# A change to a kernel

A Trainium2 kernel in raw Bass. Each change is traced through the code before it is run; then its result is given, and at the end why.

## The inputs

From the reference program:

~~~python
D_MODEL = 1024
BATCH = 1
SEQ = 512
DEPTH = 4
N_MIXERS = 3
N_HEADS = 16
HEAD_DIM = 64
Q_DIM = N_HEADS * HEAD_DIM
N_KV_HEADS = 4
GQA_GROUP = N_HEADS // N_KV_HEADS
WINDOW = 128
BLOCK = 128
GMLP_WIDTH = D_MODEL
GMLP_CHUNK = 128
GMLP_GROUPS = 8
GMLP_GROUP_DIM = GMLP_WIDTH // GMLP_GROUPS
KV_RANK = 128
IDX_HEADS = 8
IDX_DIM = 64
TOPK_MAX = 256
REL_BUCKETS = 32
REL_MAX_DIST = 128
D_FF = 2816
CONV_WIDTH = 3
EPS = 1e-6
SWA_IN = (N_HEADS + 2 * N_KV_HEADS) * HEAD_DIM
DSA_SPLITS = (Q_DIM, Q_DIM + KV_RANK, Q_DIM + KV_RANK + IDX_HEADS * IDX_DIM, Q_DIM + KV_RANK + IDX_HEADS * IDX_DIM + IDX_DIM)
DSA_IN = DSA_SPLITS[3] + IDX_HEADS
kernel_name = 'hybrid_swa_gmlp_dsa_convffn'
~~~

The reference program's inputs, by name, type and shape:

~~~text
x: float32 [1, 512, 1024]
rel_bias: float32 [32, 16]
l0_norm_pre_mix: float32 [1024]
l0_norm_post_mix: float32 [1024]
l0_attn_w_in: float32 [1024, 1536]
l0_attn_sinks: float32 [16]
l0_attn_w_out: float32 [1024, 1024]
l0_norm_pre_ffn: float32 [1024]
l0_norm_post_ffn: float32 [1024]
l0_ffn_w_up: float32 [1024, 5632]
l0_ffn_conv_w: float32 [3, 5632]
l0_ffn_conv_b: float32 [5632]
l0_ffn_w_down: float32 [2816, 1024]
l1_norm_pre_mix: float32 [1024]
l1_norm_post_mix: float32 [1024]
l1_gmlp_w_in: float32 [1024, 2048]
l1_gmlp_ln_g: float32 [1024]
l1_gmlp_ln_b: float32 [1024]
l1_gmlp_w_s: float32 [8, 128, 128]
l1_gmlp_b_s: float32 [8, 128]
l1_gmlp_w_out: float32 [1024, 1024]
l1_norm_pre_ffn: float32 [1024]
l1_norm_post_ffn: float32 [1024]
l1_ffn_w_up: float32 [1024, 5632]
l1_ffn_conv_w: float32 [3, 5632]
l1_ffn_conv_b: float32 [5632]
l1_ffn_w_down: float32 [2816, 1024]
l2_norm_pre_mix: float32 [1024]
l2_norm_post_mix: float32 [1024]
l2_dsa_w_in: float32 [1024, 1736]
l2_dsa_kv_norm: float32 [128]
l2_dsa_kidx_norm: float32 [64]
l2_dsa_w_uk: float32 [128, 16, 64]
l2_dsa_w_uv: float32 [128, 16, 64]
l2_dsa_w_out: float32 [1024, 1024]
l2_norm_pre_ffn: float32 [1024]
l2_norm_post_ffn: float32 [1024]
l2_ffn_w_up: float32 [1024, 5632]
l2_ffn_conv_w: float32 [3, 5632]
l2_ffn_conv_b: float32 [5632]
l2_ffn_w_down: float32 [2816, 1024]
l3_norm_pre_mix: float32 [1024]
l3_norm_post_mix: float32 [1024]
l3_attn_w_in: float32 [1024, 1536]
l3_attn_sinks: float32 [16]
l3_attn_w_out: float32 [1024, 1024]
l3_norm_pre_ffn: float32 [1024]
l3_norm_post_ffn: float32 [1024]
l3_ffn_w_up: float32 [1024, 5632]
l3_ffn_conv_w: float32 [3, 5632]
l3_ffn_conv_b: float32 [5632]
l3_ffn_w_down: float32 [2816, 1024]
~~~

## The kernel

This version passes the check below. Parts that the changes do not touch are left out, as marked.

~~~python
import math
from contextlib import ExitStack
import numpy as np
import concourse.bass as bass
from concourse import mybir
P = 128
D = 1024
SEQ = 512
DEPTH = 4
KT = D // P
TT = SEQ // P
HEADS = 16
HD = 64
KV_HEADS = 4
PAIRS = HEADS // 2
FF = 2816
FFT = FF // P
GROUPS = 8
IDX_HEADS = 8
TOPK = 128
BUCKETS = 32
MAX_DIST = 128
EPS = 1e-6
RING = 4
RAW = 2
AHEAD = RING
KINDS = [i % 3 for i in range(DEPTH)]
IN_SLABS = {0: 12, 1: 16, 2: 16}
OUT_SLABS = D // P
UP_SLABS = 2 * FFT
LAYER_SLABS = [IN_SLABS[k] + OUT_SLABS + UP_SLABS + FFT for k in KINDS]
BASE = [sum(LAYER_SLABS[:i]) for i in range(DEPTH)]
SLABS = sum(LAYER_SLABS)
UNITS = PAIRS * TT
ATT = {0: 0, 2: 1, 3: 2}
MASKED = -1.0e30
FUTURE = -1.0e38
TAKEN = -3.0e38
REV = 384
def bucket_rows():
    dist = np.maximum(255 - np.arange(REV), 0)
    exact = BUCKETS // 2
    df = np.maximum(dist, 1).astype(np.float32)
    large = exact + (np.log(df / np.float32(exact)) / np.float32(math.log(MAX_DIST / exact))
                     * np.float32(BUCKETS - exact)).astype(np.int32)
    bucket = np.where(dist < exact, dist, np.minimum(large, BUCKETS - 1))
    return (np.arange(BUCKETS)[:, None] == bucket[None, :]).astype(np.float32)
def build(nc, slabs, x_in, gains, conv, sinks, rel_bias, onehot, wsT, ln_g, ln_b, b_s, kv_g, kidx_g, out):
    f32, f32r, bf16 = mybir.dt.float32, mybir.dt.float32r, mybir.dt.bfloat16
    ALU = mybir.AluOpType
    ACT = mybir.ActivationFunctionType
    AX = mybir.AxisListType
    bias_dram = nc.dram_tensor("bias_dram", [P, HEADS, 2 * P], f32, kind="Internal").ap()
    bias_rows = nc.dram_tensor("bias_rows", [HEADS, REV], f32, kind="Internal").ap()
    with ExitStack() as ctx:
        def sb(name, shape, dt=f32):
            return ctx.enter_context(nc.sbuf_tensor(name, shape, dt))
        def sem(name):
            return ctx.enter_context(nc.semaphore(name))
# ... lines 60 to 68 left out
        vbuf = sb("vbuf", [P, TT, D])
        work = sb("work", [P, 4, D])
        bias = sb("bias", [P, HEADS, 2 * P])
        g_post = sb("g_post", [P, D])
        g_pre = sb("g_pre", [P, D])
        conv_sb = sb("conv_sb", [P, DEPTH, UP_SLABS, 4])
        q_stage = sb("q_stage", [P, TT, 2, P])
        halves = sb("halves", [P, 2, P])
# ... lines 77 to 87 left out
        rt = sb("rt", [P, 16])
        rinv = sb("rinv", [P, 16])
        mx = sb("mx", [P, TT, 2])
        negm = sb("negm", [P, TT, 2])
# ... lines 92 to 101 left out
        ps = ctx.enter_context(nc.psum_tensor("ps", [P, 8, SEQ], f32))
# ... lines 103 to 119 left out
        nsink_made = sem("nsink_made")
        m_done = sem("m_done")
        squared = sem("squared")
        post_rt = sem("post_rt")
# ... lines 124 to 126 left out
        pre_rt = sem("pre_rt")
        pre_r = sem("pre_r")
        xn_made = sem("xn_made")
        xn_T = sem("xn_T")
        h_hi_made = sem("h_hi_made")
# ... lines 132 to 166 left out
        u_ev = sem("u_ev")
        mix_done = sem("mix_done")
        mix_b = sem("mix_b")
        mix_u = sem("mix_u")
        ix_ss = sem("ix_ss")
        ix_ms = sem("ix_ms")
        ix_rt = sem("ix_rt")
        ix_r = sem("ix_r")
        ix_n = sem("ix_n")
        ix_T = sem("ix_T")
        c_hi_made = sem("c_hi_made")
        c_made = sem("c_made")
        qi_ev = sem("qi_ev")
        isc_mm = sem("isc_mm")
        isc_relu = sem("isc_relu")
        isc_sum = sem("isc_sum")
        isc_causal = sem("isc_causal")
        kvp_mm = sem("kvp_mm")
        kvp_ev = sem("kvp_ev")
        top_max = sem("top_max")
        top_rep = sem("top_rep")
        mask_made = sem("mask_made")
        out_done = sem("out_done")
        K_AT, Q_AT, QI_AT, SC_AT, KI_AT = 8, 16, 0, 4, 7
        WS = act[:, 8:10, :].rearrange("p a (g t) -> p (a g) t", t=P)
        LNG = act[:, 10:12, :]
        LNB = act[:, 12:14, :]
        BS = act[:, 14:16, :].rearrange("p a (g t) -> p (a g) t", t=P)
        U_AT = 16
        EXTRA = 5
        BOUNDARY = [0] + [n for b, k in zip(BASE, KINDS)
                          for n in (b + IN_SLABS[k] + OUT_SLABS, b + IN_SLABS[k] + OUT_SLABS + UP_SLABS + FFT)]
        AFTER_POOL = {n: n + AHEAD for n in BOUNDARY}
        for L in ATT:
            if KINDS[L] == 2:
                AFTER_POOL[BASE[L]] = BASE[L] + 6
                AFTER_POOL[BASE[L] + 10] = BASE[L] + 20
        def input_places(c, tiles):
            if c >= tiles - 4:
                return h_hi[:, c - tiles + 4, :], h_lo[:, c - tiles + 4, :]
            return a_hi[:, c % 2, :], a_lo[:, c % 2, :]
        def two(ap):
            return ap.rearrange("p (a b) -> p a b", a=2)
        def toks(t):
            return slice(t * P, (t + 1) * P)
        def lagged(i, j, lag):
            j -= lag
            if j < 0:
                if isinstance(i, int) and i == 0:
                    return None
                return i - 1, j + 2 * TT
            return i, j
        def unit_no(a, i, j):
            return 2 * TT * i + (UNITS * a + j)
        def keys(kind, b):
            return list(range(b + 1)) if kind == 2 else [t for t in (b - 1, b) if t >= 0]
        def score_banks(kind, par):
            if kind == 0:
                return two(ps[:, 2 * par, :])
            return ps[:, 2 * par:2 * par + 2, :]
        def unit_places(b):
            return [(work[:, row, off:off + 2 * keys_] if b != 1 else g_pre[:, more:more + 2 * keys_])
                    .rearrange("p (e c) -> p e c", e=2)
                    for row, more in (((0, 0), (2, SEQ)) if b == 3 else ((1, 0), (3, SEQ)))
                    for off, keys_ in [(6 * P if b == 0 else 0, (b + 1) * P)]]
        def out_bank(kind, par):
            return 2 * par + 1 if kind == 0 else 6
        def outT_bank(kind, j):
            return 6 + j // TT if kind == 0 else 7
        BODIES = PAIRS // 2
        LAGS = {0: (3, 4, 6, 2, 6, 4), 2: (4, 5, 6, 3, 6, 4)}
        block = ctx.enter_context(nc.Block())
        @block.sync
        def _(sp):
            def load_x(t):
                sp.dma_start(x[:, t, :], x_in[0, toks(t), :]).then_inc(x_loaded[t], 16)
            load_x(0)
            load_x(1)
            sp.dma_start(g_pre[:, :], gains[0].partition_broadcast(P)).then_inc(gains_in, 16)
            for r in range(RAW):
                sp.dma_start(raw[:, r, :], slabs[r]).then_inc(raw_in[r], 16)
                load_x(RAW + r)
            sp.dma_start(rb_sb[:, :], rel_bias).then_inc(rows_in, 16)
            sp.dma_start(act[0:BUCKETS, 0, 0:REV], onehot).then_inc(rows_in, 16)
            sp.dma_start(conv_sb[:, :, :, :], conv).then_inc(consts_in, 16)
            for s in range(2):
                sp.dma_start(sink_sb[:, s, :], sinks[s].partition_broadcast(P)).then_inc(consts_in, 16)
            sp.dma_start(kv_gain[:, :], kv_g.partition_broadcast(P)).then_inc(consts_in, 16)
            sp.dma_start(kidx_gain[:, :], kidx_g.partition_broadcast(P)).then_inc(consts_in, 16)
            with sp.Fori(1, SLABS // RAW) as i:
                for r in range(RAW):
                    sp.wait_ge(lo_made, RAW * i + (r - RAW + 1))
                    sp.dma_start(raw[:, r, :], slabs[RAW * i + r]).then_inc(raw_in[r], 16)
            sp.wait_ge(out_done, 16 * TT)
        @block.gpsimd
        def _(pool):
            pool.memset(ident[:, :], 0.0).then_inc(consts_made, 1)
            pool.memset(ident16[:, :], 0.0).then_inc(consts_made, 1)
            pool.memset(eps[:, :], EPS).then_inc(consts_made, 1)
            pool.wait_ge(consts_made, 3)
            for m in (ident, ident16):
                pool.affine_select(out=m[:, :], in_=m[:, :], compare_op=ALU.not_equal, fill=1.0, base=0,
                                   pattern=[[-1, P]], channel_multiplier=1).then_inc(consts_made, 1)
            def mask_bias(a, kind):
                pool.wait_ge(bias_in, 16 * (a + 1))
                cur = bias[:, :, P:2 * P]
                pool.affine_select(out=cur, in_=cur, compare_op=ALU.is_ge, fill=MASKED, base=0,
                                   pattern=[[0, HEADS], [-1, P]], channel_multiplier=1).then_inc(bias_ready, 1)
                prev = bias[:, :, 0:P]
                if kind == 0:
                    pool.wait_ge(bias_ready, BIAS_READY[a] - 1)
                    pool.affine_select(out=prev, in_=prev, compare_op=ALU.is_gt, fill=MASKED, base=0,
                                       pattern=[[0, HEADS], [1, P]], channel_multiplier=-1).then_inc(bias_ready, 1)
            def stage_queries(a):
                pool.wait_ge(halves_made, 1)
                pool.wait_ge(q_ev, PAIRS * (a + 1))
                def body(i, first):
                    for j in range(2 * TT):
                        b = j % TT
                        if not (first and j < TT):
                            pool.wait_ge(s_done, unit_no(a, i, j) - TT + 1)
                        pool.wait_ge(halves_made, 1)
                        pool.tensor_tensor(q_stage[:, b, :, :],
                                           act[:, 2 * i + (Q_AT + j // TT), toks(b)].unsqueeze(1).to_broadcast([P, 2, P]),
                                           halves[:, :, :], ALU.mult).then_inc(q_staged, 1)
                body(0, True)
                with pool.Fori(1, BODIES) as i:
                    body(i, False)
            def split_lo(n, end):
                if n > 0:
                    pool.wait_ge(lo_made, n)
                for c in range(n, end):
                    pool.wait_ge(hi_made, c + 1)
                    pool.tensor_tensor(w_lo[:, c % RING, :], raw[:, c % RAW, :], w_hi[:, c % RING, :].bitcast(f32),
                                       ALU.subtract).then_inc(lo_made, 1)
            split_lo(0, AFTER_POOL[0])
            for L, kind in enumerate(KINDS):
                if kind == 1:
                    pool.wait_ge(layer_in, 64)
                    pool.affine_select(out=WS, in_=WS, compare_op=ALU.is_ge, fill=0.0, base=0,
                                       pattern=[[0, GROUPS], [1, P]], channel_multiplier=-1).then_inc(ws_masked, 1)
                else:
                    mask_bias(ATT[L], kind)
                if kind == 2:
                    for b in range(1, TT):
                        pool.wait_ge(isc_sum, IDX_HEADS * b)
                        last = act[:, SC_AT + b - 1, toks(b)]
                        pool.affine_select(out=last, in_=last, compare_op=ALU.is_ge, fill=FUTURE, base=0,
                                           pattern=[[-1, P]], channel_multiplier=1).then_inc(isc_causal, 1)
                    split_lo(BASE[L] + 10, AFTER_POOL[BASE[L] + 10])
                if kind != 1:
                    stage_queries(ATT[L])
                for n in BOUNDARY[2 * L + 1:2 * L + 3]:
                    if n < SLABS:
                        split_lo(n, AFTER_POOL[n])
        @block.scalar
        def _(sc):
            squares = [0]
            def split_hi(c, i=0):
                if isinstance(i, int) and c + 4 * i >= SLABS:
                    return
                sc.wait_ge(raw_in[c % RAW], 32 * i + 16 * (c // RAW + 1))
                if not (isinstance(i, int) and c + 4 * i < RING):
                    sc.wait_ge(w_used, 4 * i + (c - RING + 1))
                sc.activation(w_hi[:, c % RING, :], raw[:, c % RAW, :], ACT.Copy).then_inc(hi_made, 1)
            def load_gains(k, post=True, pre=True):
                if k > 0 and post:
                    sc.wait_ge(xn_made, TT * k)
                    sc.dma_start(g_post[:, :], gains[2 * k - 1].partition_broadcast(P)).then_inc(gains_in, 16)
                if k < 2 * DEPTH and pre:
                    sc.dma_start(g_pre[:, :], gains[2 * k].partition_broadcast(P)).then_inc(gains_in, 16)
            def make_bias(part):
                if part == 0:
                    sc.wait_ge(rows_sb, 1)
                    sc.dma_start(bias_rows, act[0:HEADS, 1, 0:REV]).then_inc(rows_out, 16)
                elif part == 1:
                    sc.wait_ge(rows_out, 16)
                    rows = bass.AP(bias_rows.tensor, P - 1, [[REV, HEADS], [-1, P], [1, 2 * P]])
                    sc.dma_start(bias_dram.rearrange("q h s -> h q s"), rows).then_inc(rows_out, 16)
                else:
                    sc.wait_ge(rows_out, 32)
                    load_bias()
            def load_bias():
                sc.dma_start(bias[:, :, :], bias_dram).then_inc(bias_in, 16)
            def norms(k, n):
                post, pre = k > 0, k < 2 * DEPTH
                def root(places, source, column, done):
                    if squares[0]:
                        sc.wait_ge(squared, squares[0])
                    sc.activation(places, source, ACT.Square, accum_out=ss[:, column:column + 1]).then_inc(squared, 1)
                    squares[0] += 1
                    sc.wait_ge(squared, squares[0])
                    sc.activation(rt[:, column:column + 1], ss[:, column:column + 1], ACT.Sqrt,
                                  bias=eps[:, 0:1], scale=1.0 / D).then_inc(done, 1)
                def root_post(t):
                    if t < TT - 1:
                        sc.wait_ge(m_done, (TT - 1) * (k - 1) + t + 1)
                    else:
                        sc.wait_ge(w_used, n)
                    root(two(work[:, 1, :]), ps[:, 2 * t:2 * t + 2, :], t, post_rt)
                def root_pre(t):
                    if post:
                        sc.wait_ge(x_new, TT * (k - 1) + t + 1)
                    else:
                        sc.wait_ge(x_loaded[t], 16)
                    root(work[:, 1, :], x[:, t, :], 4 + t, pre_rt)
                def hi(t):
                    sc.wait_ge(xn_T, TT * k + t + 1)
                    sc.activation(h_hi[:, :, toks(t)], ps[:, 2 * t:2 * t + 2, :].rearrange(
                        "p a (k t) -> p (a k) t", t=P), ACT.Copy).then_inc(h_hi_made, 1)
                def store(t):
                    sc.wait_ge(x_new, TT * (k - 1) + t + 1)
                    sc.dma_start(out[0, toks(t), :], x[:, t, :]).then_inc(out_done, 16)
                if not post:
                    order = (root_pre, 0), (root_pre, 1), (split_hi, n), (hi, 0), (split_hi, n + 1), (hi, 1), \
                            (root_pre, 2), (split_hi, n + 2), (root_pre, 3), (hi, 2), (split_hi, n + 3), (hi, 3)
                elif pre:
                    order = (root_post, 0), (root_pre, 0), (root_post, 1), (root_post, 2), (root_pre, 1), (hi, 0), \
                            (split_hi, n), (split_hi, n + 1), (root_pre, 2), (hi, 1), (root_post, 3), (hi, 2), \
                            (split_hi, n + 2), (root_pre, 3), (split_hi, n + 3), (hi, 3)
                else:
                    order = (root_post, 0), (root_post, 1), (store, 0), (root_post, 2), (store, 1), (root_post, 3), \
                            (store, 2), (store, 3)
                for stage, number in order:
                    stage(number)
            def down(n0, tiles, ready, r0, first=False):
                def a_part(c, i=0):
                    sc.wait_ge(ready, 4 * i + (r0 + c + 1))
                    if c < tiles - 4 and not (isinstance(i, int) and 4 * i + c < 2):
                        sc.wait_ge(w_used, 4 * i + (n0 + c - 1))
                    sc.wait_ge(consts_in, 16 * EXTRA)
                    sc.activation(input_places(c, tiles)[0], act[:, 4 * i + c, :], ACT.Copy).then_inc(a_hi_made, 1)
                if first:
                    a_part(0)
                    a_part(1)
                    return
                loops = (tiles - 5) // 4
                if loops:
                    with sc.Fori(0, loops) as i:
                        for j in range(4):
                            a_part(j + 2, i)
                            split_hi(n0 + j + AHEAD, i)
                for c in range(4 * loops, tiles - 4):
                    a_part(c + 2)
                    split_hi(n0 + c + AHEAD)
                a_part(tiles - 2)
                a_part(tiles - 1)
            def attention(L):
                a, kind = ATT[L], KINDS[L]
                def evac_pT(i, j):
                    u, b = unit_no(a, i, j), j % TT
                    pT = unit_places(b)[1]
                    w = len(keys(kind, b)) * P
                    sc.wait_ge(pT_done, u + 1)
                    if not (isinstance(i, int) and i == 0 and j < TT):
                        sc.wait_ge(o_done, u - TT + 1)
                    sc.activation(pT[:, :, 0:w], ps[:, 4:6, 0:w], ACT.Copy).then_inc(pT_ev, 1)
                def exps(i, j):
                    u, b = unit_no(a, i, j), j % TT
                    scores = unit_places(b)[0]
                    w = len(keys(kind, b)) * P
                    sc.wait_ge(sm_ready, u + 1)
                    for e in range(2):
                        s = scores[:, e, 0:w]
                        last = sc.activation(s, s, ACT.Exp, bias=negm[:, b, e:e + 1],
                                             accum_out=den[:, b, e:e + 1])
                    if kind == 0:
                        last = sc.activation(es[:, b, :], es_in[:, b, :], ACT.Exp)
                    last.then_inc(p_made, 1)
                def evac_oT(i, j):
                    u = unit_no(a, i, j)
                    sc.wait_ge(oT_done, u + 1)
                    sc.wait_ge(consts_in, 16 * EXTRA)
                    sc.activation(act[:, 2 * i + j // TT, :], ps[:, outT_bank(kind, j), :], ACT.Copy).then_inc(oT_ev, 1)
                pT_lag, oT_lag = LAGS[kind][3:5]
                def step(i, j, fresh=True):
                    if (v := lagged(i, j, oT_lag)) and v[1] % TT == TT - 1 and (fresh or j < oT_lag):
                        evac_oT(*v)
                    if (v := lagged(i, j, pT_lag)) and (fresh or j < pT_lag):
                        evac_pT(*v)
                    if fresh:
                        exps(i, j)
# ... lines 449 to 456 left out
            def swa_in(L):
                n, a = BASE[L], ATT[L]
                for c in range(4):
                    split_hi(n + c + AHEAD)
                for m in range(PAIRS):
                    sc.wait_ge(w_used, n + 4 + m + 1)
                    sc.activation(act[:, Q_AT + m, :], ps[:, 4 + m % 4, :], ACT.Copy, scale=HD ** -0.5).then_inc(q_ev, 1)
                    split_hi(n + 4 + m + AHEAD)
                    if L == 0 and m < 3:
                        make_bias(m)
# ... lines 467 to 483 left out
            def dsa_in(L):
# ... lines 485 to 487 left out
                for t in range(TT):
                    sc.activation(work[:, 1, toks(t)], pin[:, t, 0:P], ACT.Square, accum_out=ss[:, 8 + t:9 + t])
                for t in range(TT):
                    last = sc.activation(work[:, 1, SEQ + HD * t:SEQ + HD * t + HD], pin[:, t, P:P + HD], ACT.Square,
                                         accum_out=ss[:, 12 + t:13 + t])
                last.then_inc(ix_ss, 1)
# ... lines 494 to 504 left out
                for r in range((TT - 1) * IDX_HEADS):
                    w = (r // IDX_HEADS + 2) * P
                    sc.wait_ge(isc_mm, r + 1)
                    if r >= 2:
                        sc.wait_ge(isc_sum, r - 1)
                    sc.activation(work[:, 1, SEQ * (r % 2):SEQ * (r % 2) + w], ps[:, 4 + r % 4, 0:w],
                                  ACT.Relu).then_inc(isc_relu, 1)
                for o in range(16):
# ... lines 513 to 524 left out
            def ffn_up(L, n0):
                def pair(c, i=0):
                    par = c % 2
                    n = 4 * i + (n0 + 2 * c)
                    for e in range(2):
# ... lines 530 to 533 left out
                        t = 4 * i + (2 * c + e)
                        sc.activation(work[:, par, e * SEQ:(e + 1) * SEQ], ps[:, 2 * par + e, :], ACT.Identity,
                                      bias=conv_sb[:, L, t, 3:4], scale=conv_sb[:, L, t, 2:3]).then_inc(tap2, 1)
                    split_hi(n0 + 2 * c + AHEAD, i)
                    sc.wait_ge(tap0, 4 * i + (UP_SLABS * L + 2 * c + 1))
                    sc.activation(work[:, par, 0:SEQ], work[:, par, 0:SEQ], ACT.Silu).then_inc(silu_done, 1)
                    split_hi(n0 + 2 * c + 1 + AHEAD, i)
                for c in range(2):
# ... lines 542 to 552 left out
            for L, kind in enumerate(KINDS):
# ... lines 554 to 562 left out
                else:
# ... lines 564 to 566 left out
                    attention(L)
                    load_gains(2 * L + 1, post=False)
                    ready, r0 = oT_ev, PAIRS * ATT[L]
                n1 = n0 + IN_SLABS[kind]
# ... lines 571 to 576 left out
                norms(2 * L + 2, n2 + UP_SLABS + FFT)
                if L + 1 < DEPTH:
                    load_gains(2 * L + 3, pre=KINDS[L + 1] == 1)
        @block.vector
        def _(ve):
            def split_lo(c, i=0):
                if isinstance(i, int) and c + 4 * i >= SLABS:
                    return
                if c in AFTER_POOL.values() and isinstance(i, int) and i == 0:
                    ve.wait_ge(lo_made, c)
                ve.wait_ge(hi_made, 4 * i + (c + 1))
                ve.tensor_tensor(w_lo[:, c % RING, :], raw[:, c % RAW, :], w_hi[:, c % RING, :].bitcast(f32),
                                 ALU.subtract).then_inc(lo_made, 1)
            def norms(k, n):
                post, pre = k > 0, k < 2 * DEPTH
                p0, q0 = TT * (k - 1), TT * k
                if k == 0:
                    ve.wait_ge(gains_in, 16)
                else:
                    ve.wait_ge(gains_in, 32 * k + (16 if pre else 0))
                def y(t):
                    ve.wait_ge(post_rt, p0 + t + 1)
                    ve.reciprocal(rinv[:, t:t + 1], rt[:, t:t + 1]).then_inc(post_r, 1)
                    if t > 0:
                        ve.wait_ge(x_new, p0 + t)
                    ve.wait_ge(post_r, p0 + t + 1)
                    ve.scalar_tensor_tensor(two(work[:, 0, :]), ps[:, 2 * t:2 * t + 2, :], rinv[:, t:t + 1],
                                            two(g_post[:, :]), ALU.mult, ALU.mult).then_inc(post_y, 1)
                def add(t):
                    ve.wait_ge(post_y, p0 + t + 1)
                    ve.tensor_tensor(x[:, t, :], x[:, t, :], work[:, 0, :], ALU.add).then_inc(x_new, 1)
                def norm(t):
                    ve.wait_ge(pre_rt, q0 + t + 1)
                    ve.reciprocal(rinv[:, 4 + t:5 + t], rt[:, 4 + t:5 + t]).then_inc(pre_r, 1)
                    if t >= 2:
                        ve.wait_ge(xn_T, q0 + t - 1)
                    ve.wait_ge(pre_r, q0 + t + 1)
                    ve.scalar_tensor_tensor(work[:, 2 + t % 2, :], x[:, t, :], rinv[:, 4 + t:5 + t], g_pre[:, :],
                                            ALU.mult, ALU.mult).then_inc(xn_made, 1)
                def lo(t):
                    ve.wait_ge(h_hi_made, q0 + t + 1)
                    ve.tensor_tensor(h_lo[:, :, toks(t)], ps[:, 2 * t:2 * t + 2, :].rearrange(
                        "p a (k t) -> p (a k) t", t=P), h_hi[:, :, toks(t)].bitcast(f32), ALU.subtract).then_inc(h_made, 1)
                if not post:
                    order = (norm, 0), (norm, 1), (lo, 0), (lo, 1), (norm, 2), (norm, 3), (lo, 2), (lo, 3)
                elif pre:
                    order = (y, 0), (add, 0), (norm, 0), (y, 1), (add, 1), (y, 2), (norm, 1), (add, 2), (lo, 0), \
                            (norm, 2), (lo, 1), (y, 3), (add, 3), (norm, 3), (lo, 2), (lo, 3)
                else:
                    order = [(stage, t) for t in range(TT) for stage in (y, add)]
                for stage, t in order:
                    stage(t)
            def down(n0, tiles, a0, first=False):
                def a_part(c, i=0):
                    hi, lo = input_places(c, tiles)
                    ve.wait_ge(a_hi_made, 4 * i + (a0 + c + 1))
                    ve.tensor_tensor(lo, act[:, 4 * i + c, :], hi.bitcast(f32), ALU.subtract).then_inc(a_made, 1)
                if first:
                    a_part(0)
                    a_part(1)
                    return
                loops = (tiles - 5) // 4
                if loops:
                    with ve.Fori(0, loops) as i:
                        for j in range(4):
                            a_part(j + 2, i)
                            split_lo(n0 + j + AHEAD, i)
                for c in range(4 * loops, tiles - 4):
                    a_part(c + 2)
                    split_lo(n0 + c + AHEAD)
                a_part(tiles - 2)
                a_part(tiles - 1)
            def attention(L):
                a, kind = ATT[L], KINDS[L]
                def add_bias(i, j):
                    u, b, par = unit_no(a, i, j), j % TT, j % 2
                    w = len(keys(kind, b)) * P
# ... lines 654 to 661 left out
                    last = ve.tensor_tensor(s[:, :, tail:w], score_banks(kind, par)[:, :, tail:w],
                                            bias[:, bass.ds(h, 2), 2 * P - near:2 * P], ALU.add)
                    if tail:
                        last = ve.tensor_tensor(s[:, :, 0:tail], score_banks(kind, par)[:, :, 0:tail],
                                                bias[:, bass.ds(h, 2), 0:1].to_broadcast([P, 2, tail]), ALU.add)
                    last.then_inc(s_added, 1)
                def maxima(i, j):
                    u, b = unit_no(a, i, j), j % TT
                    w = len(keys(kind, b)) * P
                    ve.wait_ge(s_added, u + 1)
                    ve.tensor_reduce(mx[:, b, :], unit_places(b)[0][:, :, 0:w], AX.X, ALU.max).then_inc(s_max, 1)
                def negated(i, j):
                    u, b, h, w0 = unit_no(a, i, j), j % TT, 4 * i + 2 * (j // TT), a // 2
                    ve.wait_ge(s_max, u + 1)
                    if kind == 0:
                        ve.wait_ge(nsink_made, 1)
                        ve.scalar_tensor_tensor(negm[:, b, :], mx[:, b, :], -1.0, nsink[:, w0, bass.ds(h, 2)],
                                                ALU.mult, ALU.min).then_inc(negm_made, 1)
                    else:
                        ve.tensor_scalar(negm[:, b, :], mx[:, b, :], -1.0, None, ALU.mult).then_inc(sm_ready, 1)
                def sink_in(i, j):
                    b, h, w0 = j % TT, 4 * i + 2 * (j // TT), a // 2
                    ve.wait_ge(negm_made, unit_no(w0, i, j) + 1)
                    ve.tensor_tensor(es_in[:, b, :], negm[:, b, :], sink_sb[:, w0, bass.ds(h, 2)],
                                     ALU.add).then_inc(sm_ready, 1)
                def total(i, j):
                    u, b = unit_no(a, i, j), j % TT
                    ve.wait_ge(p_made, u + 1)
                    ve.tensor_tensor(dsum[:, b, :], den[:, b, :], es[:, b, :], ALU.add).then_inc(dsum_made, 1)
                def reciprocals(i, j):
                    u, b = unit_no(a, i, j), j % TT
                    if kind == 0:
                        ve.wait_ge(dsum_made, unit_no(a // 2, i, j) + 1)
                    else:
                        ve.wait_ge(p_made, u + 1)
                    if not (isinstance(i, int) and i == 0 and j < TT):
                        ve.wait_ge(o_ev, u - TT + 1)
                    of = dsum if kind == 0 else den
                    ve.reciprocal(rden[:, b, :], of[:, b, :]).then_inc(rden_made, 1)
                def evac_o(i, j):
                    u, b, par = unit_no(a, i, j), j % TT, j % 2
                    ve.wait_ge(o_done, u + 1)
                    ve.wait_ge(rden_made, u + 1)
                    if not (isinstance(i, int) and i == 0 and j < 2):
                        ve.wait_ge(oT_done, u - 1)
                    ve.tensor_tensor(o_sb[:, par, :].rearrange("p (e d) -> p e d", e=2),
                                     ps[:, out_bank(kind, par), 0:P].rearrange("p (e d) -> p e d", e=2),
                                     rden[:, b, :].unsqueeze(2).to_broadcast([P, 2, HD]), ALU.mult).then_inc(o_ev, 1)
                o_lag = LAGS[kind][5]
                def step(i, j, fresh=True):
# ... lines 712 to 737 left out
            def swa_in(L):
# ... lines 739 to 749 left out
                if L == 0:
                    ve.wait_ge(rows_mm, 1)
                    ve.tensor_copy(act[0:HEADS, 1, 0:REV], ps[0:HEADS, 7, 0:REV]).then_inc(rows_sb, 1)
                    ve.wait_ge(consts_in, 16 * EXTRA)
                    ve.tensor_scalar(nsink[:, :, :], sink_sb[:, :, :], -1.0, None, ALU.mult).then_inc(nsink_made, 1)
                split_lo(n + 2 + AHEAD)
                split_lo(n + 3 + AHEAD)
                for m in range(PAIRS):
                    split_lo(n + 4 + m + AHEAD)
            def gmlp_in(L):
# ... lines 760 to 772 left out
                ve.wait_ge(bn2, 1)
                ve.tensor_scalar(ms[:, 8:8 + TT], bnag[:, :, 1], 1.0, EPS, ALU.mult, ALU.add).then_inc(bn_ms, 1)
                for g in range(4):
                    split_lo(n + 8 + g + AHEAD)
                ve.wait_ge(bn_rt, 1)
                ve.reciprocal(rinv[:, 8:8 + TT], rt[:, 8:8 + TT]).then_inc(bn_r, 1)
                ve.wait_ge(bn_r, 1)
                for t in range(TT):
                    ve.tensor_scalar(vbuf[:, t, :], vbuf[:, t, :], bnag[:, t, 0:1], rinv[:, 8 + t:9 + t],
                                     ALU.subtract, ALU.mult).then_inc(ln1, 1)
                ve.wait_ge(layer_in, 64)
                for t in range(TT):
                    ve.wait_ge(ln1, t + 1)
                    ve.tensor_tensor(two(vbuf[:, t, :]), two(vbuf[:, t, :]), LNG, ALU.mult).then_inc(ln2, 1)
                for t in range(TT):
                    ve.wait_ge(ln2, t + 1)
                    ve.tensor_tensor(two(vbuf[:, t, :]), two(vbuf[:, t, :]), LNB, ALU.add).then_inc(ln_done, 1)
                split_lo(n + 12 + AHEAD)
                split_lo(n + 13 + AHEAD)
                for g in range(GROUPS):
                    tmp = work[:, 0, SEQ * (g % 2):SEQ * (g % 2) + SEQ]
                    ve.wait_ge(mix_done, g + 1)
                    ve.tensor_tensor(tmp.rearrange("p (n t) -> p n t", t=P),
                                     ps[:, 4 + g % 4, :].rearrange("p (n t) -> p n t", t=P),
                                     BS[:, g:g + 1, :].to_broadcast([P, TT, P]), ALU.add).then_inc(mix_b, 1)
                    ve.wait_ge(mix_b, g + 1)
                    ve.wait_ge(u_ev, g + 1)
                    ve.tensor_tensor(act[:, g, :], tmp, act[:, U_AT + g, :], ALU.mult).then_inc(mix_u, 1)
                    if g in (1, 3):
                        split_lo(n + 14 + g // 2 + AHEAD)
                    if g == 3:
                        down(n + IN_SLABS[1], OUT_SLABS, 30 * L, first=True)
            def dsa_in(L):
# ... lines 806 to 810 left out
                ve.tensor_scalar(ms[:, 8:12], ss[:, 8:12], 1.0 / P, EPS, ALU.mult, ALU.add)
                ve.tensor_scalar(ms[:, 12:16], ss[:, 12:16], 1.0 / HD, EPS, ALU.mult, ALU.add).then_inc(ix_ms, 1)
                ve.tensor_scalar(wi[:, :, :], pin[:, :, P + HD:P + HD + IDX_HEADS],
                                 IDX_HEADS ** -0.5 * HD ** -0.5, None, ALU.mult)
                ve.wait_ge(ix_rt, 1)
                ve.reciprocal(rinv[:, 8:16], rt[:, 8:16]).then_inc(ix_r, 1)
                ve.wait_ge(ix_r, 1)
                for t in range(TT):
                    ve.scalar_tensor_tensor(cn[:, t, :], pin[:, t, 0:P], rinv[:, 8 + t:9 + t], kv_gain[:, :],
                                            ALU.mult, ALU.mult)
                for t in range(TT):
                    for e in range(2):
                        last = ve.scalar_tensor_tensor(kn[:, t, HD * e:HD * e + HD], pin[:, t, P:P + HD],
                                                       rinv[:, 12 + t:13 + t], kidx_gain[:, :], ALU.mult, ALU.mult)
                last.then_inc(ix_n, 1)
                for c in range(2, 4):
# ... lines 827 to 833 left out
                for r in range((TT - 1) * IDX_HEADS):
                    b, h = r // IDX_HEADS + 1, r % IDX_HEADS
                    w = (b + 1) * P
                    score, relu = act[:, SC_AT + b - 1, 0:w], work[:, 1, SEQ * (r % 2):SEQ * (r % 2) + w]
                    ve.wait_ge(isc_relu, r + 1)
                    if h == 0:
                        ve.tensor_scalar(score, relu, wi[:, b, 0:1], None, ALU.mult).then_inc(isc_sum, 1)
                    else:
                        ve.wait_ge(isc_sum, r)
                        ve.scalar_tensor_tensor(score, relu, wi[:, b, h:h + 1], score, ALU.mult, ALU.add)\
                          .then_inc(isc_sum, 1)
                ve.wait_ge(isc_causal, TT - 1)
# ... lines 846 to 855 left out
                for b in range(1, TT):
                    ve.wait_ge(top_rep, (rounds - 1) * (TT - 1) + b)
                    ve.tensor_scalar(mask[:, b - 1, 0:(b + 1) * P], act[:, SC_AT + b - 1, 0:(b + 1) * P],
                                     0.5 * (FUTURE + TAKEN), MASKED, ALU.is_gt, ALU.mult).then_inc(mask_made, 1)
            def ffn_up(L, n0):
                def pair(c, i=0):
                    par = c % 2
                    u0 = 4 * i + (UP_SLABS * L + 2 * c)
                    for tap, done, before, sh in ((1, tap1, tap2, 1), (0, tap0, tap1, 2)):
                        for e in range(2):
                            y = work[:, par, e * SEQ + sh:(e + 1) * SEQ]
                            t = 4 * i + (2 * c + e)
                            ve.wait_ge(before, u0 + e + 1)
                            ve.scalar_tensor_tensor(y, ps[:, 2 * par + e, 0:SEQ - sh], conv_sb[:, L, t, tap:tap + 1], y,
                                                    ALU.mult, ALU.add).then_inc(done, 1)
                    split_lo(n0 + 2 * c + AHEAD, i)
                    ve.wait_ge(silu_done, 2 * i + (FFT * L + c + 1))
                    ve.wait_ge(tap0, u0 + 2)
                    ve.tensor_tensor(act[:, 2 * i + c, :], work[:, par, 0:SEQ], work[:, par, SEQ:D],
                                     ALU.mult).then_inc(gated, 1)
                    split_lo(n0 + 2 * c + 1 + AHEAD, i)
                for c in range(2):
# ... lines 878 to 903 left out
        def _(pe):
            def forward(c, i, bank):
                s = c % RING
                pe.wait_ge(lo_made, 4 * i + (c + 1))
                for k in range(KT):
                    hi, lo = w_hi[:, s, k * P:(k + 1) * P], w_lo[:, s, k * P:(k + 1) * P]
                    pe.matmul(ps[:, bank, :], hi, h_hi[:, k, :], start=k == 0, stop=False)
                    pe.matmul(ps[:, bank, :], hi, h_lo[:, k, :], start=False, stop=False)
                    last = pe.matmul(ps[:, bank, :], lo, h_hi[:, k, :], start=False, stop=k == KT - 1)
                last.then_inc(w_used, 1)
            def forward_half(n, bank, half):
                s, two_tiles = n % RING, slice(half * 2 * P, (half + 1) * 2 * P)
                for k in range(KT):
                    hi, lo = w_hi[:, s, k * P:(k + 1) * P], w_lo[:, s, k * P:(k + 1) * P]
                    o = ps[:, bank, two_tiles]
                    pe.matmul(o, hi, h_hi[:, k, two_tiles], start=k == 0, stop=False)
                    pe.matmul(o, hi, h_lo[:, k, two_tiles], start=False, stop=False)
                    last = pe.matmul(o, lo, h_hi[:, k, two_tiles], start=False, stop=k == KT - 1)
                if half:
                    last.then_inc(w_used, 1)
            def forward_pair_tile(n, bank, t):
                s = n % RING
                o = ps[:, bank + t // 2, 256 * (t % 2):256 * (t % 2) + 256]
                for k in range(KT):
                    hi, lo = h_hi[:, k, toks(t)], h_lo[:, k, toks(t)]
                    whi, wlo = w_hi[:, s:s + 2, k * P:(k + 1) * P], w_lo[:, s:s + 2, k * P:(k + 1) * P]
                    pe.matmul(o, hi, whi, start=k == 0, stop=False)
                    pe.matmul(o, hi, wlo, start=False, stop=False)
                    last = pe.matmul(o, lo, whi, start=False, stop=k == KT - 1)
                if t == TT - 1:
                    last.then_inc(w_used, 2)
            def forward_pair(n, bank):
                pe.wait_ge(lo_made, n + 2)
                for t in range(TT):
                    forward_pair_tile(n, bank, t)
            def transposes(k, t):
                pe.wait_ge(xn_made, TT * k + t + 1)
                for q in range(KT):
                    last = pe.transpose(ps[:, 2 * t + q // 4, (q % 4) * P:(q % 4 + 1) * P],
                                        work[:, 2 + t % 2, q * P:(q + 1) * P], ident[:, :])
                last.then_inc(xn_T, 1)
            def down(n0, tiles, a0, free, k):
                def block_of(c, i, t, first=False):
                    s = (n0 + c) % RING
                    hi, lo = (part[:, toks(t)] for part in input_places(c, tiles))
                    for a, w, begin, end in ((hi, w_hi, first, False), (hi, w_lo, False, False),
                                             (lo, w_hi, False, c == tiles - 1)):
                        for half in range(2):
                            last = pe.matmul(ps[:, 2 * t + half, :], a, w[:, s, half * SEQ:(half + 1) * SEQ],
                                             start=begin, stop=end)
                    return last
                def arrived(c, i=0):
                    pe.wait_ge(a_made, 4 * i + (a0 + c + 1))
                    pe.wait_ge(lo_made, 4 * i + (n0 + c + 1))
                def tile(c, i=0):
                    arrived(c, i)
                    first = isinstance(i, int) and c + 4 * i == 0
                    for t in ([t for t in range(TT) if t not in free] + list(free) if first else range(TT)):
                        if first and t in free:
                            pe.wait_ge(*free[t])
                        last = block_of(c, i, t, first=first)
                    last.then_inc(w_used, 1)
                for c in range(4):
                    tile(c)
                loops = (tiles - 8) // 4
                if loops > 0:
                    with pe.Fori(1, 1 + loops) as i:
                        for c in range(4):
                            tile(c, i)
                for c in range(4 + 4 * loops, tiles - 4):
                    tile(c)
                for t in range(TT):
                    for c in range(tiles - 4, tiles):
                        if t == 0:
                            arrived(c)
                        last = block_of(c, 0, t)
                        if t == TT - 1:
                            last.then_inc(w_used, 1)
                        if t == TT - 1 and c == tiles - 2 and k < 2 * DEPTH:
                            transposes(k, 1)
                    if t < TT - 1:
                        last.then_inc(m_done, 1)
                    if t == 2 and k < 2 * DEPTH:
                        transposes(k, 0)
            def norms_and(k, n, kinds):
                def part(g, half):
                    for e in range(2):
                        if (k, g, half, e) == (0, 0, 0, 1):
                            transposes(k, 2)
                        if half == 0 and (e or kinds[g]):
                            pe.wait_ge(lo_made, n + 2 * g + 2)
                        elif half == 0:
                            pe.wait_ge(lo_made, n + 2 * g + 1)
                        if kinds[g]:
                            forward_pair_tile(n + 2 * g, 2 * g, 2 * half + e)
                        else:
                            forward_half(n + 2 * g + e, 2 * g + e, half)
                if k == 0:
                    transposes(k, 0)
                    transposes(k, 1)
                else:
                    transposes(k, 2)
                pe.wait_ge(h_made, TT * k + 2)
                part(0, 0)
                transposes(k, 3)
                part(1, 0)
                pe.wait_ge(h_made, TT * k + 4)
                part(0, 1)
                part(1, 1)
            def attention(L):
                a, kind = ATT[L], KINDS[L]
                kv_there = (mask_made, TT - 1) if kind == 2 else (kv_ready, a // 2 + 1)
# ... lines 1016 to 1031 left out
                def transposes(i, j):
                    u, b = unit_no(a, i, j), j % TT
                    probs = unit_places(b)[0]
                    pe.wait_ge(p_made, u + 1)
                    if not (isinstance(i, int) and i == 0 and j < 1):
                        pe.wait_ge(pT_ev, u)
                    for e in range(2):
                        for t in range(len(keys(kind, b))):
                            last = pe.transpose(ps[:, 4 + e, toks(t)], probs[:, e, toks(t)], ident[:, :])
                    last.then_inc(pT_done, 1)
                def values(i, j):
                    u, b, par = unit_no(a, i, j), j % TT, j % 2
                    pT = unit_places(b)[1]
                    tiles = keys(kind, b)
                    pe.wait_ge(pT_ev, u + 1)
                    turns = 2 if kind == 0 else 1
# ... lines 1048 to 1050 left out
                    for e in range(2):
                        col = HD * i if kind == 0 else 4 * HD * i + HD * (2 * (j // TT) + e)
                        for q, t in enumerate(tiles):
                            last = pe.matmul(ps[:, out_bank(kind, par), HD * e:HD * e + HD], pT[:, e, toks(q)],
                                             vbuf[:, t, bass.ds(col, HD)], start=q == 0, stop=q == len(tiles) - 1)
                    last.then_inc(o_done, 1)
                def out_T(i, j):
                    u, b, par = unit_no(a, i, j), j % TT, j % 2
                    pe.wait_ge(o_ev, u + 1)
                    turns = 2 if kind == 0 else 1
                    if b == 0 and not (isinstance(i, int) and i == 0 and j // TT < turns):
                        pe.wait_ge(oT_ev, 2 * i + (PAIRS * a + j // TT - turns + 1))
                    pe.transpose(ps[:, outT_bank(kind, j), toks(b)], o_sb[:, par, :], ident[:, :]).then_inc(oT_done, 1)
                lags = LAGS[kind][:3]
                def step(i, j, fresh=True):
                    if fresh:
                        scores(i, j)
                    for stage, n in zip((transposes, values, out_T), lags):
                        if (v := lagged(i, j, n)) and (fresh or j < n):
                            stage(*v)
# ... lines 1071 to 1077 left out
            def swa_in(L):
                n, a = BASE[L], ATT[L]
                if L == 0:
                    pe.wait_ge(rows_in, 32)
                    pe.matmul(ps[0:HEADS, 7, 0:REV], rb_sb[:, :], act[0:BUCKETS, 0, 0:REV], start=True, stop=True)\
                      .then_inc(rows_mm, 1)
                for m in range(PAIRS):
                    if L == 0 and m == 3:
                        pe.wait_ge(rows_sb, 1)
                    if m >= 4:
                        pe.wait_ge(q_ev, PAIRS * a + m - 3)
                    forward(n + 4 + m, 0, 4 + m % 4)
            def gmlp_in(L):
                n = BASE[L]
                def mix(g):
                    pe.wait_ge(ln_done, TT)
                    pe.wait_ge(ws_masked, 1)
                    if g >= 4:
                        pe.wait_ge(mix_b, g - 3)
                    for c in range(TT):
                        last = pe.matmul(ps[:, 4 + g % 4, toks(c)], vbuf[:, c, g * P:(g + 1) * P], WS[:, g, :],
                                         start=True, stop=True)
                    last.then_inc(mix_done, 1)
# ... lines 1101 to 1114 left out
            def dsa_in(L):
# ... lines 1116 to 1118 left out
                for part in range(2):
                    for t in range(TT):
                        last = pe.transpose(ps[:, 6 + part, toks(t)],
                                            work[:, 0, part * SEQ + t * P:part * SEQ + (t + 1) * P], ident[:, :])
                last.then_inc(ix_T, 1)
                forward(n + 5, 0, 5)
# ... lines 1125 to 1159 left out
            def ffn_up(L, n0):
                def pair(c, i=0):
                    par = c % 2
                    pe.wait_ge(tap0, 4 * i + (UP_SLABS * L + 2 * c - 2))
                    forward(n0 + 2 * c, i, 2 * par)
                    forward(n0 + 2 * c + 1, i, 2 * par + 1)
                with pe.Fori(1, FFT // 2) as i:
                    for c in range(2):
                        pair(c, i)
# ... lines 1169 to 1187 left out
BIAS_READY = [2, 3, 5]
def lay_out(inputs):
    def forward(w):
        n = w.shape[1] // P
        return list(w.reshape(KT, P, n, P).transpose(2, 1, 0, 3).reshape(n, P, D))
    def down(w):
        return list(w.reshape(-1, P, D))
    get = {k: np.asarray(v) for k, v in inputs.items()}
    slabs = []
    for L, kind in enumerate(KINDS):
# ... lines 1198 to 1216 left out
    for L in range(DEPTH):
        gains += [get[f"l{L}_{n}"] for n in ("norm_pre_mix", "norm_post_mix", "norm_pre_ffn", "norm_post_ffn")]
    conv = []
    for L in range(DEPTH):
# ... lines 1221 to 1229 left out
def kernel(**inputs):
    import concourse.bacc as bacc
    from concourse.bass_utils import run_bass_kernel_spmd
    nc = bacc.Bacc("TRN2", target_bir_lowering=False, num_devices=1, dynamic_dma_scratch_size=8192)
    arrays = lay_out(inputs)
    args = [nc.dram_tensor(n, a.shape, mybir.dt.from_np(a.dtype), kind="ExternalInput").ap() for n, a in arrays.items()]
    out = nc.dram_tensor("out", (1, SEQ, D), mybir.dt.float32, kind="ExternalOutput").ap()
    build(nc, *args, out)
    r = run_bass_kernel_spmd(nc, [arrays], core_ids=[0])
    return r.results[0]["out"]
~~~

## The check

Each version is built for the chip and then run in the instruction-level simulator with its race detector on. The run must end, and the outputs must be finite and agree with the reference within bounds. A version can fail by a data race, a semaphore race, a deadlock, NaN or inf, wrong values, a read of memory that it has not written, or a refusal by the build. The simulator fills memory that was never written with NaN and refuses most reads of bytes that still belong to an earlier tile.

## Change 1, to the kernel above

~~~diff
--- before.py
+++ after.py
@@ -194,6 +194,7 @@
         BS = act[:, 14:16, :].rearrange("p a (g t) -> p (a g) t", t=P)
         U_AT = 16
         EXTRA = 5
+        POOL_TILE = 1
         BOUNDARY = [0] + [n for b, k in zip(BASE, KINDS)
                           for n in (b + IN_SLABS[k] + OUT_SLABS, b + IN_SLABS[k] + OUT_SLABS + UP_SLABS + FFT)]
         AFTER_POOL = {n: n + AHEAD for n in BOUNDARY}
@@ -292,6 +293,11 @@
                 body(0, True)
                 with pool.Fori(1, BODIES) as i:
                     body(i, False)
+            def norm(k):
+                t = POOL_TILE
+                pool.wait_ge(pre_r, TT * k + t + 1)
+                pool.scalar_tensor_tensor(work[:, 2 + t % 2, :], x[:, t, :], rinv[:, 4 + t:5 + t], g_pre[:, :],
+                                          ALU.mult, ALU.mult).then_inc(xn_made, 1)
             def split_lo(n, end):
                 if n > 0:
                     pool.wait_ge(lo_made, n)
@@ -316,8 +322,10 @@
                     split_lo(BASE[L] + 10, AFTER_POOL[BASE[L] + 10])
                 if kind != 1:
                     stage_queries(ATT[L])
-                for n in BOUNDARY[2 * L + 1:2 * L + 3]:
-                    if n < SLABS:
+                for k in (2 * L + 1, 2 * L + 2):
+                    if k < 2 * DEPTH:
+                        n = BOUNDARY[k]
+                        norm(k)
                         split_lo(n, AFTER_POOL[n])
         @block.scalar
         def _(sc):
@@ -381,7 +389,7 @@
                     order = (root_pre, 0), (root_pre, 1), (split_hi, n), (hi, 0), (split_hi, n + 1), (hi, 1), \
                             (root_pre, 2), (split_hi, n + 2), (root_pre, 3), (hi, 2), (split_hi, n + 3), (hi, 3)
                 elif pre:
-                    order = (root_post, 0), (root_pre, 0), (root_post, 1), (root_post, 2), (root_pre, 1), (hi, 0), \
+                    order = (root_post, 0), (root_pre, 0), (root_post, 1), (root_pre, 1), (root_post, 2), (hi, 0), \
                             (split_hi, n), (split_hi, n + 1), (root_pre, 2), (hi, 1), (root_post, 3), (hi, 2), \
                             (split_hi, n + 2), (root_pre, 3), (split_hi, n + 3), (hi, 3)
                 else:
@@ -608,6 +616,10 @@
                 def norm(t):
                     ve.wait_ge(pre_rt, q0 + t + 1)
                     ve.reciprocal(rinv[:, 4 + t:5 + t], rt[:, 4 + t:5 + t]).then_inc(pre_r, 1)
+                    if post and t == POOL_TILE:
+                        return
+                    if t == 2:
+                        ve.wait_ge(xn_made, q0 + 2)
                     if t >= 2:
                         ve.wait_ge(xn_T, q0 + t - 1)
                     ve.wait_ge(pre_r, q0 + t + 1)
@@ -620,7 +632,7 @@
                 if not post:
                     order = (norm, 0), (norm, 1), (lo, 0), (lo, 1), (norm, 2), (norm, 3), (lo, 2), (lo, 3)
                 elif pre:
-                    order = (y, 0), (add, 0), (norm, 0), (y, 1), (add, 1), (y, 2), (norm, 1), (add, 2), (lo, 0), \
+                    order = (y, 0), (add, 0), (norm, 0), (y, 1), (add, 1), (norm, 1), (y, 2), (add, 2), (lo, 0), \
                             (norm, 2), (lo, 1), (y, 3), (add, 3), (norm, 3), (lo, 2), (lo, 3)
                 else:
                     order = [(stage, t) for t in range(TT) for stage in (y, add)]
@@ -979,10 +991,10 @@
                         last = block_of(c, 0, t)
                         if t == TT - 1:
                             last.then_inc(w_used, 1)
-                        if t == TT - 1 and c == tiles - 2 and k < 2 * DEPTH:
+                        if t == TT - 1 and c == tiles - 1 and k < 2 * DEPTH:
                             transposes(k, 1)
-                    if t < TT - 1:
-                        last.then_inc(m_done, 1)
+                        elif t < TT - 1 and c == tiles - 1:
+                            last.then_inc(m_done, 1)
                     if t == 2 and k < 2 * DEPTH:
                         transposes(k, 0)
             def norms_and(k, n, kinds):
~~~

### Trace

1. The hunks in order.
 - `POOL_TILE = 1` is a new name.
 - Pool gains `norm(k)`. It waits on `pre_r`, reads `x[:,1,:]`, `rinv[:,5:6]` and `g_pre`, writes `work[:,3,:]` and increments `xn_made`.
 - Pool's boundary loop runs over k and calls `norm(k)` before `split_lo`.
 - Scalar's `norms` puts `(root_pre, 1)` before `(root_post, 2)`.
 - Vector's `norm` returns early for tile 1 when `post`, and waits `xn_made >= q0 + 2` at t=2.
 - Vector's order puts `(norm, 1)` before `(y, 2)`.
 - Tensor's `down` moves `transposes(k, 1)` behind the last block, with `m_done` in an `elif`.

2. Is the Pool loop complete? `BOUNDARY` has nine entries, and the last equals `SLABS`. For L=0, k=1,2; for L=3, k=7 only, as k=8 fails `k < 2 * DEPTH`. The old test `n < SLABS` dropped the same entry. `norm` therefore runs for k=1..7, the values for which Vector has both `post` and `pre`. At k=0 Vector does tile 1 itself. Each k gets four `xn_made` increments: three by Vector and one by Pool, or four by Vector at k=0. The totals of 4(k+1) stand.

3. Operand legality: every operand of Pool's `scalar_tensor_tensor` is fp32 in SBUF: [P,1024] twice, a [P,1] scalar, and [P,1024] out. None is in PSUM, which Pool cannot touch. The same form is used on Vector with these operands. The Trainium skill does not say whether Pool takes this particular instruction, so a small risk remains.

4. Are Pool's inputs ready? At k=1 it waits `pre_r >= 6`. Vector's sixth `pre_r` increment is the reciprocal of tile 1, which writes `rinv[:,5:6]`. Before it, Vector waited `pre_rt >= 6`; Scalar's `root_pre(1)` makes that increment after `x_new >= 2`, which `add(1)` provides. So `x[:,1,:]` is final. For `g_pre`, Vector passed `gains_in >= 32*1 + 16 = 48` before any norm of k=1. These waits reach Pool through `pre_r`.

5. Can `xn_made` be met by the wrong increment? The Tensor wait for tile 0 at k=1 is `xn_made >= 5`. The candidates are Vector's norm(0) and Pool's norm(1). Pool's instruction cannot start until Vector's later reciprocal completes. The Trainium skill's "PSUM — Partial Sum Buffer" calls the Vector queue strict FIFO, with engine-attached updates at completion. Norm(0)'s instruction, several Vector instructions earlier, is thus finished, and its increment is 5 while Pool's is 6. The kernel relies on the same property where one `last.then_inc(ix_n, 1)` covers the earlier writes of `cn` and `kn`. In the other direction, Vector's norm(2) waits `xn_made >= 6` before its own increment to 7, and norm(3) gives 8. The values are strictly ordered.

6. Is `work[:,3,:]` free when Pool writes it? Within a round, Vector's norm(3) rewrites it only after `xn_T >= q0 + 2`, when `transposes(k,1)` has read it. That transpose needs `xn_made >= 4k+2`, which includes Pool's write. Between rounds, the previous row-3 transposes are covered because Vector's `lo(3)` waits `h_hi_made`, which follows `xn_T`. In attention row 3 holds `pT` for b=0,1,2; Tensor reads it in `values`, and Vector's `evac_o` waits `o_done >= u+1`. Printed `ffn_up` uses rows `par` = 0,1. Pool inherits all this through Vector's `pre_r`. The part of `attention` left out is not guessed at.

7. Can the sources be rewritten too early? The next `rinv[:,5:6]` and `x[:,1,:]` writes are Vector's, after its norm(2) wait at `q0 + 2`, which counts Pool's instruction. The `post` form of `load_gains(k)` waits `xn_made >= TT*k`, and the full total needs Pool's share, so the DMA over `g_pre` is held. When `load_gains(2L+3, pre=...)` skips `g_pre`, the next overwrite comes in attention, behind Vector work following the same wait. `load_gains(2L+1, post=False)` comes after `attention(L)` on Scalar. That covers the writers visible here.

8. Do the new orders form a cycle? For k=1:
 - Scalar runs root_post(0), root_pre(0), root_post(1), then root_pre(1), which waits `x_new >= 2`.
 - Vector reaches that with y(0), add(0), norm(0), y(1), add(1); y(1) needs `post_rt >= 2`, already supplied by root_post(1).
 - Vector's norm(1) needs root_pre(1), whose increment does not wait on Vector again.
 - Then y(2) needs root_post(2), next on Scalar, with `m_done >= 3` from Tensor.
 - Tensor after t=2 needs `xn_made >= 5`, from norm(0). It then runs t=3 and `transposes(k,1)`, which needs Pool.
 - Pool has `pre_r >= 6` independently of Tensor's last blocks. A late `stage_queries` is no obstacle: its `s_done` increments precede the down projection.
Scalar's `hi(1)` waits for that transpose only after root_pre(2), and Vector's norm(2) precedes it without needing `hi(1)`, since it waits only `xn_T >= q0 + 1`. The chain has no loop.

9. Does putting Pool's norm before `split_lo(n)` starve slabs? At the boundary `lo_made` stands at n through Vector's `down`, whose last split is n0+tiles-4-1+4 = n-1. Raw slab n+1 needs `lo_made >= n`, so Scalar's first two splits proceed. Slab n+2 needs Pool's first split; Scalar asks for it after `hi(2)`. Pool's norm depends only on root_pre(1), which is before all these. Tensor's `part(0,0)` comes later still. No circular wait.

10. The Tensor hunk: for t=0,1,2 the last c takes the `elif`, giving one `m_done` each. With t=2, `transposes(k,0)` still follows. For t=3 and c=tiles-1, `w_used` is incremented on the matmul first, reaching n, so root_post(3) is released before the tile-1 transpose. At k=8 neither branch fires on t=3, as intended.

11. Banks: `transposes(k,1)` writes banks 2,3. root_post(1) and y(1) have read them, since `xn_made >= 4k+2` follows Pool, which follows Vector's norm(1), y(1) and `post_rt`. y(2) and root_post(2) use banks 4,5, in order by `post_rt`; Tensor is on 6,7. Row 1 scratch on Scalar stays serialized by `squared`, and row 0 by `x_new >= p0 + 2` before y(2).

12. The riskiest new access is Pool's write of `work[:,3,:]` with the shared increment of `xn_made`. `pool.wait_ge(pre_r, TT * k + t + 1)` closes it from one side and `ve.wait_ge(xn_made, q0 + 2)` from the other. No fault has been found; what remains is acceptance of the Pool instruction and of the FIFO ordering by the race detector. The forecast is a pass.

Verdict before the run: it passes the check (chance of passing: 82 in 100).

### Result

The version was refused by the build.

~~~text
ValueError: I-244: Engine Pool is invalid for TensorScalarPtr instruction. Must be DVE. A scalar_tensor_tensor runs only on the Vector engine (DVE), and the compiler refuses the program. Use nc.vector.scalar_tensor_tensor
  line 1249, in kernel: build(nc, *args, out)
  line 262, in build: @block.gpsimd
  line 328, in _: norm(k)
  line 299, in norm: pool.scalar_tensor_tensor(work[:, 2 + t % 2, :], x[:, t, :], rinv[:, 4 + t:5 + t], g_pre[:, :],
~~~

## Trying a fix

The build refuses Pool's `scalar_tensor_tensor` at line 299, reached through `norm(k)` at line 328 and `build` at line 1249: as the message puts it, a scalar_tensor_tensor runs only on the Vector engine. The change set this off by copying Vector's form to Pool; step 3 left its acceptance as a risk. No other printed Pool call uses that form. The repair must keep tile 1 on Pool and compute `(x * rinv) * g_pre`. Pool's printed `tensor_tensor` calls were accepted, so two of them serve, the first with `rinv` broadcast. A `tensor_scalar` with a [P,1] operand could meet the same refusal. The second product reads what the first wrote, so it needs a completion wait. A new semaphore gives it; `xn_made` must still rise once, after the second product.

~~~diff
--- before.py
+++ after.py
@@ -188,4 +188,5 @@
         mask_made = sem("mask_made")
         out_done = sem("out_done")
+        pool_scaled = sem("pool_scaled")
         K_AT, Q_AT, QI_AT, SC_AT, KI_AT = 8, 16, 0, 4, 7
         WS = act[:, 8:10, :].rearrange("p a (g t) -> p (a g) t", t=P)
@@ -297,6 +298,9 @@
                 t = POOL_TILE
                 pool.wait_ge(pre_r, TT * k + t + 1)
-                pool.scalar_tensor_tensor(work[:, 2 + t % 2, :], x[:, t, :], rinv[:, 4 + t:5 + t], g_pre[:, :],
-                                          ALU.mult, ALU.mult).then_inc(xn_made, 1)
+                pool.tensor_tensor(work[:, 2 + t % 2, :], x[:, t, :], rinv[:, 4 + t:5 + t].to_broadcast([P, D]),
+                                   ALU.mult).then_inc(pool_scaled, 1)
+                pool.wait_ge(pool_scaled, k)
+                pool.tensor_tensor(work[:, 2 + t % 2, :], work[:, 2 + t % 2, :], g_pre[:, :],
+                                   ALU.mult).then_inc(xn_made, 1)
             def split_lo(n, end):
                 if n > 0:
~~~

Both products use `tensor_tensor` on fp32 SBUF operands, a form Pool already runs, in the old multiplication order. `norm` runs for k = 1 to 7, so `pool_scaled` stands at k when its wait asks for k. `xn_made` still gains four per round. The risks are one more semaphore, the broadcast along the last dimension on Pool, and a race the refusal hid; the printed waits show none, so a pass is likely. Chance of passing: 84 in 100.

The patched version passed the check.

The pass confirms that the build accepts the two `tensor_tensor` products, the broadcast of `rinv` included, and that the orders of the change hold in the simulator; the patched version was not run on a chip. The patch cures the fault and keeps tile 1 on Pool. It gives up the single fused instruction for two with a wait between them. No run tested that wait alone.

## Why change 1 failed

Whether Pool accepts this `scalar_tensor_tensor` is decided when the program is built, by the pair of engine and instruction; the rule here comes from the build's message. Operands that suit Pool do not help, and semaphore values and order play no part, since no program is produced. Before the change Vector issued this multiplication for all four tiles, and no printed Pool line used that instruction.

The trace in hindsight. Step 3 went wrong. It left open whether Pool takes this instruction, and then let "The same form is used on Vector with these operands" stand beside that. Use on Vector is no evidence for Pool. The printed Pool block held a warning: its compute calls were `memset`, `affine_select` and `tensor_tensor`, while every printed `scalar_tensor_tensor` was on Vector, so the change brought a new pair of engine and instruction. That sign does not prove a refusal, but whoever knows the builder's engine rule could name the failure from this one line.

Step 12 again listed acceptance of the Pool instruction as open, yet the forecast stayed at 82.

Step 6 says that in attention row 3 holds `pT` for b=0,1,2. That is wrong for b=1: `unit_places` puts that unit in `g_pre`, so row 3 holds `pT` only for b=0 and b=2. Step 8 says that Vector's norm(2) "waits only `xn_T >= q0 + 1`"; it also waits `xn_made >= q0 + 2`, which needs Pool, but that closes no cycle. Step 10's "root_post(3) is released before the tile-1 transpose" holds only for its wait on `w_used`: Scalar's order puts `(hi, 1)`, which waits for that transpose, in front of `(root_post, 3)`. None of these slips has a part in the refusal.

The refused version never ran the orders of steps 4 to 11. The patched version keeps them, with the second Pool product now making the `xn_made` increment, and it passed.

To carry over. When a change moves work from one engine to another, check for each moved instruction that the new engine accepts that very instruction; a trace of the semaphores cannot answer that.
